# A change to a kernel

A Trainium2 kernel in raw Bass for eight cores. Each change is traced through the code before it is run; then its result is given, and at the end why.

## The inputs

From the reference program:

~~~python
D_MODEL = 1024
BATCH = 8
SEQ = 4096
DEPTH = 1
N_HEADS = 8
HEAD_DIM = 64
D_ATTN = N_HEADS * HEAD_DIM
BLOCK = 256
TOPK = 3
Q_CHUNK = 32
NUM_BUCKETS = 32
MAX_DISTANCE = 128
D_RNN = D_MODEL
RNN_BLOCKS = 16
RNN_BLOCK_DIM = D_RNN // RNN_BLOCKS
CONV_WIDTH = 4
LRU_C = 8.0
D_FF = 4 * D_MODEL
EPS = 1e-6
IN_SPLITS = (D_ATTN, D_ATTN, D_ATTN, D_RNN, D_RNN, D_MODEL, D_MODEL)
D_IN = sum(IN_SPLITS)
kernel_name = "hybrid_moba_rglru_gated_block"
def setup_inputs(seed: int = 0) -> dict:
    key = jax.random.key(seed)
    ks = jax.random.split(key, 20)
    L, D = DEPTH, D_MODEL
    nrm = lambda k, shape, s: jax.random.normal(k, shape, jnp.float32) * s
    u = jax.random.uniform(ks[13], (L, D_RNN), jnp.float32, minval=0.9, maxval=0.999)
    sa = u ** (1.0 / LRU_C)
    lam = jnp.log(sa) - jnp.log1p(-sa)
    return {
        "x": nrm(ks[0], (BATCH, SEQ, D), 1.0),
        "norm1_w": 1.0 + nrm(ks[1], (L, D), 0.02),
        "w_in": nrm(ks[2], (L, D, D_IN), D ** -0.5),
        "b_gate": nrm(ks[3], (L, 2, D), 0.1),
        "q_norm_w": 1.0 + nrm(ks[4], (L, HEAD_DIM), 0.02),
        "k_norm_w": 1.0 + nrm(ks[5], (L, HEAD_DIM), 0.02),
        "rel_bias": nrm(ks[6], (NUM_BUCKETS, N_HEADS), 0.2),
        "conv_w": nrm(ks[7], (L, CONV_WIDTH, D_RNN), CONV_WIDTH ** -0.5),
        "conv_b": nrm(ks[8], (L, D_RNN), 0.02),
        "w_rg_a": nrm(ks[9], (L, RNN_BLOCKS, RNN_BLOCK_DIM, RNN_BLOCK_DIM), RNN_BLOCK_DIM ** -0.5),
        "b_rg_a": nrm(ks[10], (L, D_RNN), 0.1),
        "w_rg_i": nrm(ks[11], (L, RNN_BLOCKS, RNN_BLOCK_DIM, RNN_BLOCK_DIM), RNN_BLOCK_DIM ** -0.5),
        "b_rg_i": nrm(ks[12], (L, D_RNN), 0.1),
        "lru_lambda": lam,
        "w_proj_attn": nrm(ks[14], (L, D_ATTN, D), D_ATTN ** -0.5),
        "w_proj_rnn": nrm(ks[15], (L, D_RNN, D), D_RNN ** -0.5),
        "w_out": nrm(ks[16], (L, D, D), D ** -0.5),
        "norm2_w": 1.0 + nrm(ks[17], (L, D), 0.02),
        "w_ff1": nrm(ks[18], (L, D, D_FF), D ** -0.5),
        "w_ff2": nrm(ks[19], (L, D_FF, D), D_FF ** -0.5),
    }
~~~

## The kernel

This version passes the check below. Parts that the changes do not touch are left out, as marked.

~~~python
import math
import heapq
import contextlib
import numpy as np
import ml_dtypes
import concourse.bass as bass
import concourse.mybir as mybir
from concourse.bass_utils import run_bass_kernel_spmd
F32 = mybir.dt.float32
BF16 = mybir.dt.bfloat16
AF = mybir.ActivationFunctionType
ALU = mybir.AluOpType
AX = mybir.AxisListType
S, D, NH, DH = 4096, 1024, 8, 64
DFF = 4096
NT, CH, NCH, TPC = 32, 512, 8, 4
NB = 16
EPS = 1e-6
NEG = -30000.0
NCORES = 8
class Op:
    __slots__ = ("eng", "fn", "reads", "writes", "dsem", "cost", "lat", "nbytes", "fam", "prio", "nowaw", "tag", "extra")
class Prog:
    ENGS = ("sync", "scalar", "vector", "gpsimd", "tensor")
    HOP = 120.0
    HOPT = 350.0
    FAMS = {"exp": (0,), "tanh": (0, 1), "gelu": (1,), "sqrt": (2,), "ln": (3,), "expln": (3,)}
    def __init__(self):
        self.ops = []
        self.regions = {}
        self.serial = 0
        self.bias = 0.0
        self.latest = {}
    def region(self, name, lo, hi):
        self.serial += 1
        self.regions[name] = (lo, hi, self.serial)
    def add(self, eng, fn, reads=(), writes=(), dsem=None, cost=100.0, lat=0.0, nbytes=0, fam=None, nowaw=False, tag="", extra=()):
        o = Op()
        o.extra = extra
        o.eng, o.fn, o.reads, o.writes, o.dsem = eng, fn, tuple(reads), tuple(writes), dsem
        o.cost, o.lat, o.nbytes, o.fam, o.nowaw, o.tag = cost, lat, nbytes, fam, nowaw, tag
        o.prio = len(self.ops) + self.bias
        self.ops.append(o)
        for k in o.writes:
            self.latest[k] = len(self.ops) - 1
        return len(self.ops) - 1
    def after(self, *keys):
        return tuple(self.latest[k] for k in keys)
# ... lines 49 to 198 left out
    WGAP = 700.0
# ... lines 200 to 241 left out
    def emit(self, nc, final_keys, filler=None):
# ... lines 243 to 249 left out
        def skip(j, i):
            return ops[j].eng == "tensor" and ops[i].eng == "tensor"
# ... lines 252 to 306 left out
        sems = {s: stack.enter_context(nc.semaphore(s.replace(":", "_"))) for s in names}
# ... lines 308 to 311 left out
        def run(ename, h):
            for i in order[ename]:
                for s, v in waits[i]:
                    h.wait_ge(sems[s], v)
                ins = ops[i].fn(h)
                if sig[i] is not None:
                    ins.then_inc(sems[sig[i][0]], 16 if ops[i].dsem is not None else 1)
            if ename == "sync":
                for s, v in fw.items():
                    h.wait_ge(sems[s], v)
# ... lines 322 to 324 left out
                def _(e):
                    run("sync", e)
                @block.scalar
                def _(e):
                    run("scalar", e)
                @block.vector
                def _(e):
                    run("vector", e)
                @block.gpsimd
                def _(e):
                    run("gpsimd", e)
                @block.tensor
                def _(e):
                    run("tensor", e)
def _t5_bucket(n):
    n = np.maximum(n, 0)
    nf = np.maximum(n, 1).astype(np.float32)
    large = 16 + (np.log(nf / np.float32(16)) / np.float32(math.log(8.0)) * np.float32(16)).astype(np.int32)
    large = np.minimum(large, 31)
    return np.where(n < 16, n, large)
def _host_consts():
    c = {}
    c["c_identb"] = np.eye(128, dtype=np.float32).astype(ml_dtypes.bfloat16)
    G = np.zeros((33, 384), np.float32)
# ... lines 349 to 357 left out
    E = np.zeros((16, S), np.float32)
# ... lines 359 to 376 left out
def build_nc():
    nc = bass.Bass("TRN2", target_bir_lowering=False)
    def dt_in(name, shape, dt=F32):
        return nc.dram_tensor(name, list(shape), dt, kind="ExternalInput").ap()
    def scr(name, shape, dt):
        return nc.dram_tensor(name, list(shape), dt, kind="Internal").ap()
# ... lines 383 to 393 left out
    qk_d = dt_in("qk_col", [128, 2])
    relb_d = dt_in("rel_bias", [32, NH])
    pvec_d = dt_in("pvec", [128, 8 * 11])
    cid_d = dt_in("c_identb", [128, 128], BF16)
# ... lines 398 to 401 left out
    outT_d = nc.dram_tensor("outT", [D, S], F32, kind="ExternalOutput").ap()
    scr_w = scr("scr_w", [NH, 384], F32)
    bt_s = scr("bt_s", [128, NH * 256], BF16)
    VW = 288
    q_s = scr("q_s", [NCH, 2, 128, 4, 256], BF16)
    k_s = scr("k_s", [NB, 128, 4, 256], BF16)
    v_s = scr("v_s", [128, NCH, NH, VW], BF16)
    t1_s = scr("t1_s", [NCH, 8, 128, 512], F32)
    rm_s = scr("rm_s", [NCH, 8, 128, 512], F32)
# ... lines 411 to 415 left out
    P = Prog()
# ... lines 417 to 419 left out
    peak = [0]
    def fsize(ap):
        n_ = 1
        for d_ in ap.shape[1:]:
            n_ *= d_
        return n_
    def alloc(name, shape, dtype):
        h = st[-1].enter_context(nc.sbuf_tensor("s_" + name, [128] + list(shape), dtype, align_bytes=64))
        esz = 4 if dtype == F32 else 2
        n_ = esz
        for s_ in shape:
            n_ *= s_
        lo = (cur[0] + 63) // 64 * 64
        cur[0] = lo + n_
        peak[0] = max(peak[0], cur[0])
        P.region(name, lo, lo + n_)
        full = (slice(None),) * (len(shape) + 1)
        return h[full]
    with root:
        banks = [root.enter_context(nc.psum_tensor("bank%d" % i, [128, 512], F32)) for i in range(8)]
        bankf = [b[:, :] for b in banks]
        bankb = [b[:, :].bitcast(BF16) for b in banks]
        def op(eng, meth, reads, writes, tag="", cost=None, **kw):
            lat = 0.0
            fam = None
            if eng == "tensor":
                nmov = fsize(kw["rhs"]) if "rhs" in kw else 128
                c_ = max(nmov / 2.4 + 2.6, 28.0)
                if "rhs" in kw and kw["rhs"].dtype == F32:
                    c_ *= 4
                lat = 170.0
            else:
                ref = kw.get("out", kw.get("ap", kw.get("in_")))
                nel = fsize(ref)
                src = kw.get("in_", kw.get("in0", None))
                ps = any(r[0] == "B" and len(r) == 2 for r in reads)
                if eng == "scalar":
                    nel = max(nel, fsize(src))
                    c_ = (nel + (172 if ps else 224)) / 1.2 + 10.0
                    for p_ in ("scale", "bias"):
                        if p_ in kw and not isinstance(kw[p_], (int, float)):
                            c_ += 90.0
                    lat = 90.0
                elif eng == "vector":
                    if meth == "tensor_reduce":
                        nel = fsize(src)
                    r_ = 1.0
                    if meth in ("tensor_copy", "tensor_scalar", "memset"):
                        if src is not None and src.dtype == BF16 and ref.dtype == BF16:
                            r_ = 0.5
                        elif not ps:
                            r_ = 0.5
                    if meth == "tensor_tensor_scan":
                        r_ = 2.1
                    if meth == "reciprocal":
                        r_ = 6.0
                    c_ = nel * r_ / 0.96 + (150.0 if ps else 130.0)
                    if meth == "scalar_tensor_tensor":
                        c_ += 50.0
                else:
                    c_ = nel * (1.8 if meth == "tensor_tensor" else 1.4) + 150.0
                    if kw.get("op", None) == ALU.pow:
                        c_ = nel * 170.0 + 400.0
                if eng == "scalar" and "func" in kw:
                    fam = {AF.Exp: "exp", AF.Tanh: "tanh", AF.Ln: "ln", AF.Sqrt: "sqrt", AF.Gelu_apprx_tanh: "gelu"}.get(kw["func"])
                    fam = kw.pop("fam", fam)
            if cost is not None:
                c_ = cost
            return P.add(eng, lambda e, m=meth, kw=kw: getattr(e, m)(**kw), reads, writes, cost=c_, lat=lat, fam=fam, tag=tag or (writes[0] if writes else ""))
        def dma(q, out, in_, dsem, reads, writes, nowaw=False, extra=()):
            esz = 4 if in_.dtype == F32 else 2
            nb = esz * in_.shape[0] * fsize(in_)
            return P.add(q, lambda e: e.dma_start(out=out, in_=in_), reads, writes, dsem=dsem,
                         cost=(1000.0 if q == "gpsimd" else 80.0), nbytes=nb, nowaw=nowaw, tag="dma:" + dsem, extra=extra)
        identb = alloc("identb", [128], BF16)
        pvec = alloc("pvec", [8, 11], F32)
        nwc = alloc("nwc", [8], F32)
        nsp = alloc("nsp", [8], F32)
        hbias = alloc("hbias", [8, 4], F32)
        tmp8 = alloc("tmp8", [8], F32)
        qkcol = alloc("qkcol", [2], F32)
        qkw = alloc("qkw", [1], F32)
        kmBD = alloc("kmBD", [4, 2, 16], BF16)
        mtab = alloc("mtab", [3, 16, 16], F32)
        onesf = alloc("onesf", [128], F32)
        BT = alloc("BT", [NH, 256], BF16)
        base2 = cur[0]
        st.append(contextlib.ExitStack())
        wx = [alloc("wx%d" % p, [8, 256], BF16) for p in range(4)]
        wy = [alloc("wy%d" % p, [8, 256], BF16) for p in range(4)]
        wbda = alloc("wbda", [8, 128], BF16)
        wbdi = alloc("wbdi", [8, 128], BF16)
        hstate = alloc("hstate", [16], F32)[:, 0:8]
        NR = 4
        xr = [alloc("xr%d" % i, [CH + 3], F32) for i in range(8)]
        endX = cur[0]
        st.append(contextlib.ExitStack())
        qc0 = alloc("qc0", [4, CH], BF16)
        kc0 = alloc("kc0", [4, CH], BF16)
        vc0 = alloc("vc0", [NH, VW], BF16)
        NPA = 4
        PTa = [alloc("PTa%d" % i, [CH], BF16) for i in range(NPA)]
        otma = alloc("otma", [4, 512], BF16)
        oTa = alloc("oTa", [4, CH], BF16)
        rcpa = alloc("rcpa", [4], F32)
        tabx = alloc("tabx", [NH], F32)
        Gs = alloc("Gs", [384], F32)
        wrow = alloc("wrow", [384], F32)
        Js = alloc("Js", [128], BF16)
        hk2 = alloc("hk2", [NH, 256], BF16)
        endA0 = cur[0]
        st.pop().close()
        cur[0] = endX
        RNAMES = (("cv", CH, F32), ("cvb", CH, BF16), ("rr", CH, F32), ("ii", CH, F32), ("aa", CH, F32), ("gq", CH, F32))
        cv, cvb, rr, ii, aa, gq = [[alloc("%s%d" % (nm, i), [n_], d_) for i in range(NR)] for nm, n_, d_ in RNAMES]
        endR = cur[0]
        assert endA0 <= endR
        NHB = 3
        hTb = [None] * 3
        for i in range(2):
            hTb[i] = alloc("hTb%d" % i, [TPC, 8, 128], BF16)
        NORN = 16
# ... lines 542 to 544 left out
        NXS, NHT = 4, 6
# ... lines 546 to 553 left out
        kst = [alloc("kstr%d" % i, [4, 256], BF16) for i in range(2)]
        vst = alloc("vst", [NH, VW], BF16)
        stat = alloc("stat", [4], F32)
        mhalf = alloc("mhalf", [16], F32)
# ... lines 558 to 560 left out
        hT = [alloc("hT%d" % i, [8, 128], BF16) for i in range(NHT)]
        pA_peak = cur[0]
        orn, wga, wgr, wpr = [], [], [], []
        tok_tiles = x_d.rearrange("(n p) d -> n p d", p=128)
        def load_x(t, extra=()):
            dma("sync", xs[t % NXS], tok_tiles[t], "x%d" % (t % NXS), [], ["xs%d" % (t % NXS)], extra=extra)
        dma("sync", identb, cid_d, "c0a", [], ["identb"])
        load_x(0)
        dma("sync", nw, nw_d, "c0b", [], ["nw"])
        for j in range(3):
            dma("gpsimd", wqkv[j], wqkv_d[j].rearrange("p (a b) -> p a b", a=8), "wqkv%d" % j, [], ["wqkv%d" % j], extra=P.after("xs%d" % j) if j else ())
            if j == 0:
                for t in range(1, NXS):
                    load_x(t)
        op("vector", "memset", [], ["mhalf"], ap=mhalf, constant=-0.5)
        dma("sync", qkcol, qk_d, "c0e", [], ["qkcol"])
        op("vector", "scalar_tensor_tensor", ["qkcol"], ["qkw"], out=qkw, in0=qkcol[:, 0:1], scalar=DH ** -0.5,
           in1=qkcol[:, 1:2], op0=ALU.mult, op1=ALU.mult)
        op("vector", "memset", [], ["kmBD"], ap=kmBD.rearrange("p a b c -> p (a b c)"), constant=0.0)
        op("vector", "memset", [], ["onesf"], ap=onesf, constant=1.0)
        op("vector", "memset", [], ["hstate"], ap=hstate, constant=0.0)
        for v_, vk in ((vc0, "vc0"), (vst, "vst")):
            op("gpsimd", "memset", [], [vk], ap=v_.rearrange("p a b -> p (a b)"), constant=1.0)
        def bias_table(late):
            op("vector", "memset", [], ["tabx"], ap=tabx[32:33, :], constant=NEG)
            dma("sync", tabx[0:32, :], relb_d, "c1a", [], ["tabx"], extra=late)
            dma("sync", Gs[0:33, :], cG_d, "c1b", [], ["Gs"], extra=late)
            dma("sync", Js, cJ_d, "c1c", [], ["Js"], extra=late)
        def bias_table1():
            b = tbank()
            op("tensor", "matmul", ["tabx", "Gs"], ["B%d" % b], out=bankf[b][0:8, 0:384], lhsT=tabx[0:33, :], rhs=Gs[0:33, :], start=True, stop=True)
            op("vector", "tensor_copy", ["B%d" % b], ["wrow"], out=wrow[0:8, :], in_=bankf[b][0:8, 0:384])
            dma("sync", scr_w, wrow[0:8, :], "c2", ["wrow"], ["scr_w"])
            dma("gpsimd", hk2, bass.AP(scr_w.tensor, 0, [[1, 128], [384, NH], [1, 256]]), "c3", ["scr_w"], ["hk2"])
        def bias_table2(g):
            b = rbank()
            op("tensor", "matmul", ["hk2", "Js"], ["B%d" % b], out=bankf[b], lhsT=Js, rhs=hk2[:, 2 * g:2 * g + 2, :].rearrange("p a b -> p (a b)"), start=True, stop=True)
            op("vector", "tensor_copy", ["B%d" % b], ["BT"], out=BT[:, 2 * g:2 * g + 2, :], in_=bankf[b].rearrange("p (a b) -> p a b", a=2, b=256))
        def ring(banks_):
            box = [0]
            def take():
                b = banks_[box[0] % len(banks_)]
                box[0] += 1
                return b
            return take
# ... lines 606 to 609 left out
        def FEn(t):
# ... lines 611 to 615 left out
            op("scalar", "activation", ["xs%d" % s], ["junk", "stat:%d" % sl], out=junk, in_=xs[s], func=AF.Square, scale=D ** -0.5, accum_out=stat[:, sl:sl + 1])
            op("gpsimd", "tensor_scalar", ["stat:%d" % sl], ["stat:%d" % sl], out=stat[:, sl:sl + 1], in0=stat[:, sl:sl + 1], scalar1=EPS, scalar2=None, op0=ALU.add)
            op("gpsimd", "tensor_tensor", ["stat:%d" % sl, "mhalf"], ["rstd:%d" % sl], out=rstd[:, sl:sl + 1], in0=stat[:, sl:sl + 1], in1=mhalf[:, 0:1], op=ALU.pow)
            op("vector", "scalar_tensor_tensor", ["xs%d" % s, "rstd:%d" % sl, "nw"], ["hb%d" % hi], out=hb[hi], in0=xs[s], scalar=rstd[:, sl:sl + 1],
               in1=nw, op0=ALU.mult, op1=ALU.mult)
# ... lines 621 to 628 left out
        def FEmm(t, j):
            hk = "hT%d" % (t % NHT)
            h_ = hT[t % NHT]
            b = abank()
            for dt_ in range(8):
                op("tensor", "matmul", [hk, "wqkv%d" % j], ["B%d" % b], tag="qkv", out=bankf[b], lhsT=h_[:, dt_, :],
                   rhs=wqkv[j][:, dt_, :], start=(dt_ == 0), stop=(dt_ == 7))
            return b
        def FEv(t):
            c, tl = t // TPC, t % TPC
            v_, vk = (vc0, "vc0") if c == 0 else (vst, "vst")
            b = FEmm(t, 2)
            op("scalar", "copy", ["B%d" % b], [vk], out=v_[:, :, 0:260].rearrange("p h (t e) -> p h t e", t=4)[:, :, tl, 0:64],
               in_=bankf[b].rearrange("p (a b) -> p a b", a=8, b=64))
            if tl == TPC - 1:
                dma("sync", v_s[:, c], v_, vk, [vk], ["v_s%d" % c])
        def FEp(t, j):
# ... lines 646 to 649 left out
            dst, dk = ((qa[s], "qa%d" % s), (ktm[s], "ktm%d" % s))[j]
            b = FEmm(t, j)
            op("scalar", "activation", ["B%d" % b], ["sq%d" % j], out=sq[j], in_=bankf[b], func=AF.Square, scale=DH ** -0.5)
            op("vector", "tensor_reduce", ["sq%d" % j], [sk], out=ss_, in_=sq[j].rearrange("p (a b) -> p a b", a=8, b=64), axis=AX.X, op=ALU.add)
            op("gpsimd", "tensor_scalar", [sk], [sk], out=ss_, in0=ss_, scalar1=EPS, scalar2=None, op0=ALU.add)
            op("gpsimd", "tensor_tensor", [sk, "mhalf"], [sk], out=ss_, in0=ss_, in1=mhalf[:, 0:8], op=ALU.pow)
            op("vector", "tensor_tensor", ["B%d" % b, sk], [dk], out=dst.rearrange("p (a b) -> p a b", a=8, b=64),
               in0=bankf[b].rearrange("p (a b) -> p a b", a=8, b=64), in1=ss_.unsqueeze(2).to_broadcast([128, 8, 64]), op=ALU.mult)
            g = (t // 2) % 2
            o_ = (t % 2) * 128
            nb_ = t // 2
            b = tbank()
            for hp in range(4):
                op("tensor", "transpose", [dk, "identb"], ["B%d" % b], out=bankb[b][:, hp * 128:(hp + 1) * 128], in_=dst[:, hp * 128:(hp + 1) * 128], identity=identb)
            src = bankb[b][:, 0:512].rearrange("p (a b) -> p a b", a=4, b=128)
            if c == 0:
                qk_, kk_, o_ = "qc0:%d" % t, "kc0:%d" % t, t * 128
                q_, k_ = qc0, kc0
            else:
                qk_, kk_ = "qstr%d" % g, "kstr%d" % g
                q_, k_ = qst[g], kst[g]
            if j == 0:
                op("vector", "tensor_copy", ["B%d" % b], [qk_], out=q_[:, :, o_:o_ + 128], in_=src)
                if t % 2 == 1 and c > 0:
                    dma("sync", q_s[c, nb_ % 2], q_, qk_, [qk_], ["q_s%d_%d" % (c, nb_ % 2)])
                return
            op("scalar", "activation", ["B%d" % b, "qkw"], [kk_], out=k_[:, :, o_:o_ + 128], in_=src, func=AF.Identity, scale=qkw)
            if t % 2 == 1:
                kks = [kk_] if c > 0 else ["kc0:%d" % (t - 1), kk_]
                k_ = k_ if c > 0 else kc0[:, :, (t - 1) * 128:(t + 1) * 128]
                dma("sync", k_s[nb_], k_, "kst%d" % g, kks, ["k_s%d" % nb_])
                if nb_ < NB - 1:
                    op("vector", "tensor_reduce", kks, ["kms"], out=kms, in_=k_, axis=AX.X, op=ALU.add)
                    for h2 in range(2):
                        op("vector", "tensor_scalar", ["kms"], ["kmBD:%d" % nb_], out=kmBD[h2 * 64:(h2 + 1) * 64, :, h2, nb_], in0=kms[h2 * 64:(h2 + 1) * 64, :],
                           scalar1=1.0 / 256, scalar2=None, op0=ALU.mult)
        def attention0():
            units = []
            n = [0]
            def unit(h, kt):
                def f():
                    hp, r0 = h // 2, (h % 2) * 64
                    q0 = kt * 128
                    nq = CH - q0
                    nb_ = min(256, nq)
                    pi = n[0] % NPA
                    n[0] += 1
                    op("tensor", "matmul", ["kc0:%d" % kt] + ["qc0:%d" % i for i in range(kt, 4)], ["B6"], tag="S0", out=bankf[6][:, 0:nq],
                       lhsT=kc0[r0:r0 + 64, hp, q0:q0 + 128], rhs=qc0[r0:r0 + 64, hp, q0:CH], start=True, stop=True)
                    op("vector", "tensor_tensor", ["B6", "BT"], ["B6"], tag="bias0", out=bankf[6][:, 0:nb_], in0=bankf[6][:, 0:nb_], in1=BT[:, h, 0:nb_], op=ALU.add)
                    op("scalar", "activation", ["B6"], ["PTa%d" % pi], out=PTa[pi][:, 0:nq], in_=bankf[6][:, 0:nq], func=AF.Exp, fam="expln")
                    for qt in range(kt, 4):
                        op("tensor", "matmul", ["PTa%d" % pi, "vc0"], ["B5"], tag="AV0", out=bankf[5][:, qt * 65:(qt + 1) * 65],
                           lhsT=PTa[pi][:, (qt - kt) * 128:(qt - kt + 1) * 128], rhs=vc0[:, h, kt * 65:(kt + 1) * 65], start=(kt == 0 and qt == 0),
                           stop=(kt == 3), skip_group_check=True)
                    if kt == 3:
                        o4 = bankf[5][:, 0:260].rearrange("p (a b) -> p a b", a=4, b=65)
                        op("vector", "reciprocal", ["B5"], ["rcpa"], out=rcpa, in_=o4[:, :, 64])
                        op("vector", "tensor_tensor", ["B5", "rcpa"], ["otma:%d" % h], out=otma[:, :, h * 64:(h + 1) * 64], in0=o4[:, :, 0:64],
                           in1=rcpa.unsqueeze(2).to_broadcast([128, 4, 64]), op=ALU.mult)
                return f
            def fin(qt):
                def f():
                    b = 5 + qt % 2
                    for g in range(4):
                        op("tensor", "transpose", ["otma:%d" % h for h in range(NH)] + ["identb"], ["B%d" % b], tag="oT0", out=bankb[b][:, g * 128:(g + 1) * 128],
                           in_=otma[:, qt, g * 128:(g + 1) * 128], identity=identb)
                    op("vector", "tensor_copy", ["B%d" % b], ["oTa:%d" % qt], out=oTa[:, :, qt * 128:(qt + 1) * 128],
                       in_=bankb[b][:, 0:512].rearrange("p (a b) -> p a b", a=4, b=128))
                    if qt == 3:
                        dma("sync", oT_s, oTa, "oTa", ["oTa:%d" % i for i in range(4)], ["oT_s"])
                return f
            return [unit(h, kt) for h in range(NH) for kt in range(4)] + [fin(qt) for qt in range(4)]
        wB = []
        for p in range(4):
# ... lines 725 to 729 left out
        def HLOAD(c):
            i = c % NHB
            dma("sync", hTb[i], h_s.rearrange("t p a b -> p t a b")[:, c * TPC:(c + 1) * TPC], "hTb%d" % i, ["h_s%d" % t for t in range(c * TPC, (c + 1) * TPC)], ["hTb%d" % i])
        def RNN(c, cts, bank):
            hk = ["hTb%d" % (c % NHB)]
            h_ = hTb[c % NHB]
            for ct in cts:
                r = ct % NR
                p = ct // 2
                o_ = (ct % 2) * 128
                bx, by = bank(), bank()
                for b, w_, wk in ((bx, wx[p], "wx%d" % p), (by, wy[p], "wy%d" % p)):
                    for dt_ in range(8):
                        op("tensor", "matmul", hk + [wk], ["B%d" % b], tag="xy", out=bankf[b], lhsT=w_[:, dt_, o_:o_ + 128], rhs=h_[:, :, dt_, :],
                           start=(dt_ == 0), stop=(dt_ == 7))
                if c == 0:
                    op("vector", "memset", [], ["xr%d:h" % ct], ap=xr[ct][:, 0:3], constant=0.0)
                else:
                    op("vector", "tensor_copy", ["xr%d:m" % ct], ["xr%d:h" % ct], out=xr[ct][:, 0:3], in_=xr[ct][:, CH:CH + 3])
# ... lines 749 to 752 left out
                for j in range(3):
                    op("vector", "scalar_tensor_tensor", ["xr%d:m" % ct, "xr%d:h" % ct, "pvec", "cv%d" % r], ["cv%d" % r], out=cv[r], in0=xr[ct][:, j:j + CH],
                       scalar=pvec[:, ct, j:j + 1], in1=cv[r], op0=ALU.mult, op1=ALU.add)
                op("gpsimd", "tensor_copy", ["cv%d" % r], ["cvb%d" % r], out=cvb[r], in_=cv[r])
        def RNN2(c, g, bank):
            cts = range(NR * g, NR * g + NR)
            for ct in cts:
                r = ct % NR
                ba, bi = bank(), bank()
                op("tensor", "matmul", ["cvb%d" % r, "wbda"], ["B%d" % ba], tag="ai", out=bankf[ba], lhsT=wbda[:, ct, :], rhs=cvb[r], start=True, stop=True)
                op("tensor", "matmul", ["cvb%d" % r, "wbdi"], ["B%d" % bi], tag="ai", out=bankf[bi], lhsT=wbdi[:, ct, :], rhs=cvb[r], start=True, stop=True)
                op("scalar", "activation", ["B%d" % ba, "hbias"], ["rr%d" % r], out=rr[r], in_=bankf[ba], func=AF.Tanh, scale=0.5, bias=hbias[:, ct, 0:1])
                op("scalar", "activation", ["B%d" % bi, "hbias"], ["ii%d" % r], out=ii[r], in_=bankf[bi], func=AF.Tanh, scale=0.5, bias=hbias[:, ct, 1:2])
            for ct in cts:
                r = ct % NR
                op("scalar", "activation", ["rr%d" % r, "nsp"], ["aa%d" % r], out=aa[r], in_=rr[r], func=AF.Exp, scale=nsp[:, ct:ct + 1], bias=nsp[:, ct:ct + 1])
                op("vector", "tensor_scalar", ["aa%d" % r], ["aa%d" % r], out=aa[r], in0=aa[r], scalar1=1.0, scalar2=None, op0=ALU.min)
                op("gpsimd", "tensor_tensor", ["aa%d" % r], ["rr%d" % r], out=rr[r], in0=aa[r], in1=aa[r], op=ALU.mult)
            for ct in cts:
                r = ct % NR
                op("scalar", "activation", ["rr%d" % r], ["rr%d" % r], out=rr[r], in_=rr[r], func=AF.Sqrt, scale=-0.25, bias=0.25)
            for ct in cts:
# ... lines 775 to 780 left out
                op("vector", "tensor_copy", ["ii%d" % r], ["hstate:%d" % ct], out=hstate[:, ct:ct + 1], in_=ii[r][:, CH - 1:CH])
                op("gpsimd", "tensor_tensor", ["ii%d" % r, "gq%d" % r], ["orn%d" % so], out=orn[so], in0=ii[r], in1=gq[r], op=ALU.mult)
        for t in range(4):
            FEn(t)
# ... lines 785 to 790 left out
        for t in range(4, NT):
# ... lines 792 to 795 left out
            FEv(t)
            if t % 2 == 0 and wB:
                w_, src, nm = wB.pop(0)
                dma("gpsimd", w_, src.rearrange("p (a b) -> p a b", a=8), nm, [], [nm], extra=P.after("hT%d" % (t % NHT)))
            if t == 6:
                late = P.after("hT%d" % (t % NHT))
# ... lines 802 to 806 left out
                op("vector", "tensor_scalar", ["tmp8"], ["nsp"], out=nsp, in0=tmp8, scalar1=-4.0, scalar2=None, op0=ALU.mult)
                for jj, src in enumerate((5, 6, 8, 9)):
                    op("vector", "tensor_scalar", ["pvec"], ["hbias"], out=hbias[:, :, jj], in0=pvec[:, :, src], scalar1=0.5, scalar2=None, op0=ALU.mult)
            if t == 5:
                bias_table(P.after("hT%d" % (t % NHT)))
# ... lines 812 to 853 left out
        def GA(c, m, bank):
# ... lines 855 to 862 left out
            if c == 0:
# ... lines 864 to 867 left out
                op("vector", "scalar_tensor_tensor", ["B%d" % b, "t1_%d" % s], ["t1_%d" % s], out=t1[s], in0=t1[s], scalar=1.0, in1=bankf[b], op0=ALU.add, op1=ALU.mult)
                if m % 2 == 1 and p < 2:
                    WPS(p + 2)
            dma("sync", t1_s[c, m], t1[s], "t1_%d" % s, ["t1_%d" % s], ["t1_s%d_%d" % (c, m)])
        def GR(c, m, bank):
            h_ = hTb[c % NHB]
            p, o_ = m // 2, (m % 2) * 128
            s = m % 2
            sos = [(c * 8 + i) % NORN for i in range(8)]
            b = bank()
            for dt_ in range(8):
                op("tensor", "matmul", ["hTb%d" % (c % NHB), "wgr%d" % p], ["B%d" % b], tag="gate", out=bankf[b], lhsT=wgr[p][:, dt_, o_:o_ + 128], rhs=h_[:, :, dt_, :],
                   start=(dt_ == 0), stop=(dt_ == 7))
            op("scalar", "activation", ["B%d" % b, "hbias"], ["t2_%d" % s], out=t2[s], in_=bankf[b], func=AF.Tanh, scale=0.5, bias=hbias[:, m, 3:4])
            b = bank()
            for kt in range(8):
                op("tensor", "matmul", ["orn%d" % sos[kt], "wpr%d" % p], ["B%d" % b], tag="pr", out=bankf[b], lhsT=wpr[p][:, kt, o_:o_ + 128],
                   rhs=orn[sos[kt]], start=(kt == 0), stop=(kt == 7))
            op("vector", "scalar_tensor_tensor", ["B%d" % b, "t2_%d" % s], ["t2_%d" % s], out=t2[s], in0=t2[s], scalar=1.0, in1=bankf[b], op0=ALU.add, op1=ALU.mult)
            if c == 0:
                dma("sync", t1x[s], t1_s[0, m], "t1x%d" % s, ["t1_s0_%d" % m], ["t1x%d" % s])
                op("gpsimd", "tensor_tensor", ["t2_%d" % s, "t1x%d" % s], ["mst%d" % s], out=mst[s], in0=t2[s], in1=t1x[s], op=ALU.add)
                dma("sync", mT_s[:, m, :], mst[s], "mst%d" % s, ["mst%d" % s], ["mT_s%d" % m])
                return
            dma("sync", rm_s[c, m], t2[s], "t2_%d" % s, ["t2_%d" % s], ["rm_s%d_%d" % (c, m)])
        wslab = [0]
        def WCAST(key):
            if wslab[0] < 16:
                i = wslab[0]
                dma("gpsimd", wff_s[i], wff_d[i], "wc%d" % (i % 4), [], ["wff_s%d" % i, "wcq%d" % (i % 4)], extra=P.after(key))
                wslab[0] += 1
        def WPS(p):
            dma("gpsimd", wps[p % 2], wpa_d.rearrange("p (k n) -> p k n", k=4)[:, :, p * 256:(p + 1) * 256], "wps%d" % (p % 2), [], ["wps%d" % (p % 2)])
        dma("sync", oTb, oT_s, "oTb", ["oT_s"], ["oTb"])
        for p in range(4):
            if p < 2:
                WPS(p)
            dma("gpsimd", wga[p], wr_d[2, p].rearrange("p (a b) -> p a b", a=8), "wga%d" % p, [], ["wga%d" % p])
        for p in range(4):
            dma("gpsimd", wgr[p], wr_d[3, p].rearrange("p (a b) -> p a b", a=8), "wgr%d" % p, [], ["wgr%d" % p])
            dma("gpsimd", wpr[p], wpr_d[p].rearrange("p (a b) -> p a b", a=8), "wpr%d" % p, [], ["wpr%d" % p])
        def stageB(s, g, between=None):
            if s + g > 0:
                RNN(s, range(NR * g, NR * g + NR), dbank)
            if g == 0 and 0 < s < NCH - 1:
                HLOAD(s + 1)
            for half in range(2):
# ... lines 915 to 922 left out
            if s == 1:
                if g == 0:
                    dma("gpsimd", wpo_s[:, 0:4 * D], wpa_d, "wc0", [], ["wpo_s0", "wcq0"], extra=P.after("orn8"))
                else:
                    dma("gpsimd", wpo_s[:, 4 * D:12 * D], wo_d, "wc1", [], ["wpo_s1", "wcq1"], extra=P.after("orn12"))
            elif s > 1:
                for _ in range(2):
# ... lines 930 to 939 left out
        mT = alloc("mT", [8, CH], BF16)
        kTr = [alloc("kTr0", [S], BF16)]
        sqt = [alloc("sqt%d" % i, [CH], F32) for i in range(2)]
        alloc("gap", [16], F32)
# ... lines 944 to 947 left out
        assert cur[0] <= endX, (cur[0], endX)
        qT = [alloc("qT%d" % i, [NH, CH], BF16) for i in (1, 0)][::-1]
        kTr.append(alloc("kTr1", [S], BF16))
        Vr = [alloc("Vr%d" % i, [NCH * VW], BF16) for i in range(2)]
        otm = alloc("otm", [4, 512], BF16)
        qp = alloc("qp", [4, CH], BF16)
        gm = alloc("gm", [NH, 16], F32)
        top8 = alloc("top8", [NH, 8], F32)
        m01 = alloc("m01", [NH, 16], F32)
        mskT = alloc("mskT", [CH], BF16)
        assert cur[0] <= endR, (cur[0], endR)
        NPT = 6
        PT = [alloc("PT%d" % i, [CH], BF16) for i in range(4)]
# ... lines 961 to 967 left out
        NRL = 2
# ... lines 969 to 971 left out
        NW = 4
        wsl = [alloc("wsl%d" % i, [4096], BF16) for i in range(2)]
        uT = alloc("uT", [16, CH], BF16)
        wsl += [alloc("wsl%d" % i, [4096], BF16) for i in (2, 3)]
        x1T += [alloc("x1T%d" % i, [CH], F32) for i in range(8, NX1)]
        oT[0] = alloc("oT0", [4, CH], BF16)
        rl.append(alloc("rl1", [CH], F32))
        t1r = [alloc("t1r%d" % i, [CH], F32) for i in range(2)]
        rmr = [alloc("rmr%d" % i, [CH], F32) for i in range(2)]
        p2_peak = cur[0]
        SB = [0, 1, 3]
        OB = [2, 4]
        DB = [5, 6, 7]
        sctr, octr, gctr, pctr, hctr = [0], [0], [0], [0], [0]
        def gbank():
            b = DB[gctr[0] % 3]
            gctr[0] += 1
            return b
        def QLOAD(c):
            s = c % 2
            ks = ["q_s%d_0" % c, "q_s%d_1" % c]
            if c > 1:
                for b in range(2):
                    dma("sync", qp[:, :, b * 256:(b + 1) * 256], q_s[c, b], "qp%d" % b, ks, ["qp:%d" % b])
            for h2 in range(2):
                for b in range(2):
                    dma("sync", qT[s].rearrange("p (a e) n -> p a e n", e=2)[0:64, :, h2, b * 256:(b + 1) * 256], q_s[c, b, h2 * 64:(h2 + 1) * 64],
                        "qT%d_%d%d" % (s, h2, b), ks, ["qT%d:%d%d" % (s, h2, b)])
        free3 = [False]
        def sbank(c):
            b = SB[sctr[0] % (3 if free3[0] else 2)]
            sctr[0] += 1
            return b
        def GM(c, tl):
            s = c % 2
            b = (c * TPC + tl) // 2
            if b >= 4:
                bk = sbank(c)
                for hp in range(4):
                    op("tensor", "matmul", ["qp:0", "qp:1"] + ["kmBD:%d" % i for i in range(b)] + ["kmBD"], ["B%d" % bk], tag="gm", out=bankf[bk][:, hp * 32:(hp + 1) * 32],
                       lhsT=qp[:, hp, tl * 128:(tl + 1) * 128], rhs=kmBD[:, hp, :, :].rearrange("p a b -> p (a b)"), start=True, stop=True)
                op("vector", "tensor_tensor", ["B%d" % bk, "mtab"], ["gm"], out=gm, in0=bankf[bk][:, 0:128].rearrange("p (a b) -> p a b", a=8, b=16),
                   in1=mtab[:, 0, b, :].unsqueeze(1).to_broadcast([128, 8, 16]), op=ALU.add)
                for h in range(NH):
                    op("vector", "max", ["gm"], ["top8:%d" % h], cost=150.0, out=top8[:, h, :], in_=gm[:, h, :])
                op("vector", "tensor_tensor", ["gm"] + ["top8:%d" % h for h in range(NH)], ["m01"], out=m01, in0=gm,
                   in1=top8[:, :, 2:3].to_broadcast([128, 8, 16]), op=ALU.is_lt)
                op("vector", "tensor_tensor", ["m01", "mtab"], ["maskb"], out=maskb.rearrange("p (a b) -> p a b", a=8), in0=m01,
                   in1=mtab[:, 1, b, :].unsqueeze(1).to_broadcast([128, 8, 16]), op=ALU.mult)
            else:
                op("vector", "tensor_copy", ["mtab"], ["maskb"], out=maskb.rearrange("p (a b) -> p a b", a=8),
                   in_=mtab[:, 2, b, :].unsqueeze(1).to_broadcast([128, 8, 16]))
            bk = sbank(c)
            op("tensor", "transpose", ["maskb", "identb"], ["B%d" % bk], out=bankb[bk][:, 0:128], in_=maskb, identity=identb)
            op("vector", "tensor_copy", ["B%d" % bk], ["mskT:%d" % tl], out=mskT[:, tl * 128:(tl + 1) * 128], in_=bankb[bk][:, 0:128])
            if tl == TPC - 1:
                for h in range(NH):
                    dma("sync", qT[s][64:80, h, :], mskT[h * 16:(h + 1) * 16, :], "mk%d" % h, ["mskT:%d" % i for i in range(TPC)], ["qT%d:m%d" % (s, h)])
        egeo = [None, None]
        kvuse = [[], []]
        def KVLOAD(c, h):
            s = hctr[0] % 2
            hctr[0] += 1
            n = c + 1
            g = min(c, 4)
            if egeo[s] != g and c > 1:
                egeo[s] = g
                dma("sync", kTr[s][64:80, :], cE_d[g], "cE%d" % s, [], ["kTr%d:E" % s])
            hn = PACK(c)
            ks = ["k_s%d" % i for i in range(2 * n)]
            used = tuple(kvuse[s])
            kvuse[s] = []
            for i in range(hn):
                r0 = ((h + i) % 2) * 64
                dma("sync", kTr[s][0:64, i * n * 512:(i + 1) * n * 512].rearrange("p (b n) -> p b n", n=256),
                    k_s.rearrange("b p a n -> p a b n")[r0:r0 + 64, (h + i) // 2, 0:2 * n], "kTr%d_%d" % (s, i), ks, ["kTr%d:%d" % (s, i)], nowaw=True, extra=used)
                dma("sync", Vr[s][:, i * n * VW:(i + 1) * n * VW].rearrange("p (b n) -> p b n", b=n), v_s[:, 0:n, h + i],
                    "Vr%d_%d" % (s, i), ["v_s%d" % i for i in range(n)], ["Vr%d:%d" % (s, i)], nowaw=True, extra=used)
            return s
        def PACK(c):
            return {1: 4, 2: 2, 3: 2}.get(c, 1)
        def attention(c):
            s = c % 2
            units = []
            box = {}
            def head(h):
                nk = 4 * c + 4
                hi = h % PACK(c)
                def unit(kt):
                    def f():
                        if kt == 0:
                            if hi == 0:
                                box["s"] = KVLOAD(c, h)
                            box["ob"] = OB[octr[0] % 2]
                            octr[0] += 1
                        ks = box["s"]
                        ob = box["ob"]
                        sb = sbank(c)
                        pi = pctr[0] % NPT
                        pctr[0] += 1
                        q0 = max(0, kt - 4 * c) * 128
                        nq = CH - q0
                        bias = None
                        if kt == 4 * c - 1:
                            bias = (0, 128, 128)
                        elif kt >= 4 * c:
                            bias = (q0, 0, min(256, nq))
                        v0 = (hi * (c + 1) + kt // 4) * VW + (kt % 4) * 65
                        qk = ["qT%d:%d0" % (s, h % 2), "qT%d:%d1" % (s, h % 2)]
                        kr = 64
                        if c > 1:
                            qk += ["qT%d:m%d" % (s, h), "kTr%d:E" % ks]
                            kr = 80
                        op("tensor", "matmul", ["kTr%d:%d" % (ks, hi)] + qk, ["B%d" % sb], tag="S", out=bankf[sb][:, 0:nq],
                           lhsT=kTr[ks][0:kr, hi * nk * 128 + kt * 128:hi * nk * 128 + (kt + 1) * 128], rhs=qT[s][0:kr, h, q0:CH], start=True, stop=True)
                        if bias is not None:
                            qb, b0, nb_ = bias
                            sl_ = bankf[sb][:, qb - q0:qb - q0 + nb_]
                            op("vector", "tensor_tensor", ["B%d" % sb, "BT"], ["B%d" % sb], tag="bias", out=sl_, in0=sl_, in1=BT[:, h, b0:b0 + nb_], op=ALU.add)
                        op("scalar", "activation", ["B%d" % sb], ["PT%d" % pi], out=PT[pi][:, 0:nq], in_=bankf[sb][:, 0:nq], func=AF.Exp, fam="expln")
                        for qt in range(q0 // 128, 4):
                            last = op("tensor", "matmul", ["PT%d" % pi, "Vr%d:%d" % (ks, hi)], ["B%d" % ob], tag="AV", out=bankf[ob][:, qt * 65:(qt + 1) * 65],
                               lhsT=PT[pi][:, qt * 128 - q0:(qt + 1) * 128 - q0], rhs=Vr[ks][:, v0:v0 + 65], start=(kt == 0 and qt == 0),
                               stop=(kt == nk - 1), skip_group_check=True)
                        if kt == nk - 1:
                            kvuse[ks].append(last)
                            o4 = bankf[ob][:, 0:260].rearrange("p (a b) -> p a b", a=4, b=65)
                            op("vector", "reciprocal", ["B%d" % ob], ["rcp"], out=rcp, in_=o4[:, :, 64])
                            op("vector", "tensor_tensor", ["B%d" % ob, "rcp"], ["otm:%d" % h], out=otm[:, :, h * 64:(h + 1) * 64], in0=o4[:, :, 0:64],
                               in1=rcp.unsqueeze(2).to_broadcast([128, 4, 64]), op=ALU.mult)
                    return f
                return [((CH - max(0, kt - 4 * c) * 128) / 2.4 + 120.0, unit(kt)) for kt in range(nk)]
            units.append((0.0, lambda: QLOAD(c)))
            if c > 1:
                units += [(100.0, lambda tl=tl: GM(c, tl)) for tl in range(TPC)]
            for h in range(NH):
                units += head(h)
            def fin(qt):
                def f():
                    bk = sbank(c)
                    for g in range(4):
                        op("tensor", "transpose", ["otm:%d" % h for h in range(NH)] + ["identb"], ["B%d" % bk], tag="oT", out=bankb[bk][:, g * 128:(g + 1) * 128],
                           in_=otm[:, qt, g * 128:(g + 1) * 128], identity=identb)
                    op("vector", "tensor_copy", ["B%d" % bk], ["oT%d:%d" % (s, qt)], out=oT[s][:, :, qt * 128:(qt + 1) * 128],
                       in_=bankb[bk][:, 0:512].rearrange("p (a b) -> p a b", a=4, b=128))
                return f
# ... lines 1118 to 1121 left out
        def WLOAD():
            i = wctr[0]
            if i >= NCH * 16:
                return
            wctr[0] += 1
            s = i % NW
            dma("sync", wsl[s], wff_s[i % 16], "wsl%d" % s, ["wff_s%d" % (i % 16)], ["wsl%d" % s])
        def gating(c):
            s = c % 2
            def unit(m):
                def f():
                    r = m % 2
                    ta, tk, ra, rk = t1r[r], "t1r%d" % r, rmr[r], "rmr%d" % r
                    dma("sync", ta, t1_s[c, m], tk, ["t1_s%d_%d" % (c, m)], [tk])
                    dma("sync", ra, rm_s[c, m], rk, ["rm_s%d_%d" % (c, m)], [rk])
                    b = gbank()
                    for kt in range(4):
                        op("tensor", "matmul", ["oT%d:%d" % (s, i) for i in range(4)] + ["wpa"], ["B%d" % b], tag="pa", out=bankf[b], lhsT=wpa[:, kt, m * 128:(m + 1) * 128],
                           rhs=oT[s][:, kt, :], start=(kt == 0), stop=(kt == 3))
                    op("vector", "scalar_tensor_tensor", ["B%d" % b, tk], [tk], out=ta, in0=ta, scalar=1.0, in1=bankf[b], op0=ALU.add, op1=ALU.mult)
                    op("gpsimd" if m % 2 == 0 else "vector", "tensor_tensor", [tk, rk], ["mT:%d" % m], out=mT[:, m, :], in0=ta, in1=ra, op=ALU.add)
                return f
            return [(870.0, unit(m)) for m in range(8)]
        def outproj(c):
            def unit(dt_):
                def f():
                    xi = (c * 8 + dt_) % NX1
                    xk = "x1T%d" % xi
                    dma("sync", x1T[xi], xT_d[dt_ * 128:(dt_ + 1) * 128, c * CH:(c + 1) * CH], "xl%d" % xi, [], [xk])
                    b = gbank()
                    for kt in range(8):
                        op("tensor", "matmul", ["mT:%d" % i for i in range(8)] + ["wo:0", "wo:1"], ["B%d" % b], tag="op", out=bankf[b], lhsT=wo[:, kt, dt_ * 128:(dt_ + 1) * 128],
                           rhs=mT[:, kt, :], start=(kt == 0), stop=(kt == 7))
                    op("vector", "scalar_tensor_tensor", ["B%d" % b, xk], [xk], out=x1T[xi], in0=bankf[b], scalar=0.5, in1=x1T[xi], op0=ALU.mult, op1=ALU.add)
                    if dt_ == 0:
                        op("scalar", "activation", [xk], ["ss"], out=ss, in_=x1T[xi], func=AF.Square, scale=D ** -0.5)
                    else:
                        q_ = dt_ % 2
                        op("scalar", "activation", [xk], ["sqt%d" % q_], out=sqt[q_], in_=x1T[xi], func=AF.Square, scale=D ** -0.5)
                        op("vector" if dt_ == 7 else "gpsimd", "tensor_tensor", ["sqt%d" % q_, "ss"], ["ss"], out=ss, in0=ss, in1=sqt[q_], op=ALU.add)
                    if dt_ == 7:
                        b2 = gbank()
                        op("tensor", "matmul", ["ss", "onesf"], ["B%d" % b2], tag="nrm", out=bankf[b2], lhsT=onesf, rhs=ss, start=True, stop=True)
                        op("scalar", "activation", ["B%d" % b2], ["rs2"], out=rs2, in_=bankf[b2], func=AF.Ln, bias=EPS)
                        op("scalar", "activation", ["rs2"], ["rs2"], out=rs2, in_=rs2, func=AF.Exp, scale=-0.5, fam="expln")
                        for d2 in range(8):
                            xj = (c * 8 + d2) % NX1
                            op("vector", "scalar_tensor_tensor", ["x1T%d" % xj, "rs2", "nwc"], ["h2T:%d" % d2], out=h2T[:, d2, :], in0=x1T[xj], scalar=nwc[:, d2:d2 + 1],
                               in1=rs2, op0=ALU.mult, op1=ALU.mult)
                return f
# ... lines 1172 to 1174 left out
        def W1(c, half):
            def unit(f_):
                def f():
                    if f_ % 4 == 0:
                        WLOAD()
                    s = wuse[0] % NW
                    if f_ % 4 == 3:
                        wuse[0] += 1
                    w_ = wsl[s].rearrange("p (a b) -> p a b", a=8)
                    b = gbank()
                    r = rctr[0] % NRL
                    rctr[0] += 1
                    for dt_ in range(8):
                        op("tensor", "matmul", ["h2T:%d" % dt_, "wsl%d" % s], ["B%d" % b], tag="W1", out=bankf[b], lhsT=w_[:, dt_, (f_ % 4) * 128:(f_ % 4 + 1) * 128],
                           rhs=h2T[:, dt_, :], start=(dt_ == 0), stop=(dt_ == 7))
                    op("scalar", "activation", ["B%d" % b], ["rl%d" % r], out=rl[r], in_=bankf[b], func=AF.Relu)
                    op("gpsimd" if f_ % 3 == 2 else "vector", "tensor_tensor", ["rl%d" % r], ["uT:%d" % f_], out=uT[:, f_, :], in0=rl[r], in1=rl[r], op=ALU.mult)
                return f
            return [(1730.0, unit(f_)) for f_ in range(16)]
        def W2(c, half):
            def unit(dt_):
                def f():
                    if dt_ % 2 == 0:
                        WLOAD()
                    s = wuse[0] % NW
                    if dt_ % 2 == 1:
                        wuse[0] += 1
                    w_ = wsl[s].rearrange("p (a b c) -> p a b c", a=2, b=16)
                    xi = (c * 8 + dt_) % NX1
                    xk = "x1T%d" % xi
                    b = gbank()
                    for f_ in range(16):
                        op("tensor", "matmul", ["uT:%d" % f_, "wsl%d" % s], ["B%d" % b], tag="W2", out=bankf[b], lhsT=w_[:, dt_ % 2, f_, :],
                           rhs=uT[:, f_, :], start=(f_ == 0), stop=(f_ == 15))
                    op("vector", "tensor_tensor", ["B%d" % b, xk], [xk], out=x1T[xi], in0=bankf[b], in1=x1T[xi], op=ALU.add)
                    if half == 1:
                        dma("sync", outT_d[dt_ * 128:(dt_ + 1) * 128, c * CH:(c + 1) * CH], x1T[xi], "xs%d" % xi, [xk], ["out%d_%d" % (c, dt_)])
                return f
# ... lines 1213 to 1217 left out
        def KVLOAD(c, h):
            return first.pop() if first else kv1(c, h)
        wpo = wpo_s.rearrange("p (a b) -> p a b", a=12)
        def early():
            for i in range(2):
                dma("sync", mT[:, 4 * i:4 * i + 4, :], mT_s[:, 4 * i:4 * i + 4, :], "mT%d" % i, ["mT_s%d" % m for m in range(4 * i, 4 * i + 4)], ["mT:%d" % m for m in range(4 * i, 4 * i + 4)])
                dma("sync", wo[:, 4 * i:4 * i + 4, :], wpo[:, 4 + 4 * i:8 + 4 * i, :], "wo", ["wpo_s1"], ["wo:%d" % i])
# ... lines 1225 to 1229 left out
        def gate1u(m):
            def f():
                GR(NCH - 1, m, gbank7)
                if m == 7:
                    free3[0] = True
            return f
        dense = []
        marks = {}
        def extend(us):
            dense.extend(us)
# ... lines 1240 to 1286 left out
        def fill(e, b):
            return e.matmul(out=bankf[b], lhsT=ones, rhs=ones.unsqueeze(1).to_broadcast([128, 4, 128]), start=True, stop=True)
# ... lines 1289 to 1294 left out
    def f(a):
        return np.ascontiguousarray(np.asarray(a, dtype=np.float32))
    def ktile(w, cols):
        k, n = w.shape
        return np.ascontiguousarray(w.reshape(k // 128, 128, n // cols, cols).transpose(2, 1, 0, 3)).reshape(n // cols, 128, (k // 128) * cols)
# ... lines 1300 to 1324 left out
    qk = np.stack([f(inputs["q_norm_w"][0]), f(inputs["k_norm_w"][0])], axis=1)
# ... lines 1326 to 1334 left out
def kernel(**inputs):
    x = np.asarray(inputs["x"], dtype=np.float32)
    shared = _prep_inputs(inputs)
    nc = build_nc()
    in_maps = []
    for i in range(NCORES):
        m = dict(shared)
        m["x"] = np.ascontiguousarray(x[i])
        m["xT"] = np.ascontiguousarray(x[i].T)
        in_maps.append(m)
    res = run_bass_kernel_spmd(nc, in_maps, core_ids=list(range(NCORES)))
    return np.stack([np.ascontiguousarray(np.asarray(r["outT"], dtype=np.float32).T) for r in res.results], axis=0)
~~~

## The check

Each version is built for the chip and then run in the instruction-level simulator with its race detector on. The run must end, and the outputs must be finite and agree with the reference within bounds. A version can fail by a data race, a semaphore race, a deadlock, NaN or inf, wrong values, a read of memory that it has not written, or a refusal by the build. The simulator fills memory that was never written with NaN and refuses most reads of bytes that still belong to an earlier tile.

## Change 1, to the kernel above

~~~diff
--- before.py
+++ after.py
@@ -514,7 +514,7 @@
         xr = [alloc("xr%d" % i, [CH + 3], F32) for i in range(8)]
         endX = cur[0]
         st.append(contextlib.ExitStack())
-        qc0 = alloc("qc0", [4, CH], BF16)
+        qc0 = alloc("qc0", [NH, CH], BF16)
         kc0 = alloc("kc0", [4, CH], BF16)
         vc0 = alloc("vc0", [NH, VW], BF16)
         NPA = 4
@@ -579,6 +579,8 @@
         op("vector", "memset", [], ["kmBD"], ap=kmBD.rearrange("p a b c -> p (a b c)"), constant=0.0)
         op("vector", "memset", [], ["onesf"], ap=onesf, constant=1.0)
         op("vector", "memset", [], ["hstate"], ap=hstate, constant=0.0)
+        for h2 in range(2):
+            op("vector", "memset", [], ["qc0:z"], ap=qc0.rearrange("p (a e) n -> p a e n", e=2)[(1 - h2) * 64:(2 - h2) * 64, :, h2, :], constant=0.0)
         for v_, vk in ((vc0, "vc0"), (vst, "vst")):
             op("gpsimd", "memset", [], [vk], ap=v_.rearrange("p a b -> p (a b)"), constant=1.0)
         def bias_table(late):
@@ -668,6 +670,11 @@
             else:
                 qk_, kk_ = "qstr%d" % g, "kstr%d" % g
                 q_, k_ = qst[g], kst[g]
+            if j == 0 and c == 0:
+                for h2 in range(2):
+                    op("vector", "tensor_copy", ["B%d" % b, "qc0:z"], [qk_], out=q_.rearrange("p (a e) n -> p a e n", e=2)[h2 * 64:(h2 + 1) * 64, :, h2, o_:o_ + 128],
+                       in_=src[h2 * 64:(h2 + 1) * 64])
+                return
             if j == 0:
                 op("vector", "tensor_copy", ["B%d" % b], [qk_], out=q_[:, :, o_:o_ + 128], in_=src)
                 if t % 2 == 1 and c > 0:
@@ -688,14 +695,14 @@
             n = [0]
             def unit(h, kt):
                 def f():
-                    hp, r0 = h // 2, (h % 2) * 64
+                    hp = h // 2
                     q0 = kt * 128
                     nq = CH - q0
                     nb_ = min(256, nq)
                     pi = n[0] % NPA
                     n[0] += 1
                     op("tensor", "matmul", ["kc0:%d" % kt] + ["qc0:%d" % i for i in range(kt, 4)], ["B6"], tag="S0", out=bankf[6][:, 0:nq],
-                       lhsT=kc0[r0:r0 + 64, hp, q0:q0 + 128], rhs=qc0[r0:r0 + 64, hp, q0:CH], start=True, stop=True)
+                       lhsT=kc0[:, hp, q0:q0 + 128], rhs=qc0[:, h, q0:CH], start=True, stop=True)
                     op("vector", "tensor_tensor", ["B6", "BT"], ["B6"], tag="bias0", out=bankf[6][:, 0:nb_], in0=bankf[6][:, 0:nb_], in1=BT[:, h, 0:nb_], op=ALU.add)
                     op("scalar", "activation", ["B6"], ["PTa%d" % pi], out=PTa[pi][:, 0:nq], in_=bankf[6][:, 0:nq], func=AF.Exp, fam="expln")
                     for qt in range(kt, 4):
@@ -990,6 +997,9 @@
         def QLOAD(c):
             s = c % 2
             ks = ["q_s%d_0" % c, "q_s%d_1" % c]
+            if c == 1:
+                for h in range(0, NH, 4):
+                    op("vector", "memset", [], ["qT%d:m%d" % (s, i) for i in range(h, h + 4)], ap=qT[s][64:80, h:h + 4, :].rearrange("p a b -> p (a b)").bitcast(F32), constant=0.0)
             if c > 1:
                 for b in range(2):
                     dma("sync", qp[:, :, b * 256:(b + 1) * 256], q_s[c, b], "qp%d" % b, ks, ["qp:%d" % b])
@@ -1034,7 +1044,7 @@
             hctr[0] += 1
             n = c + 1
             g = min(c, 4)
-            if egeo[s] != g and c > 1:
+            if egeo[s] != g:
                 egeo[s] = g
                 dma("sync", kTr[s][64:80, :], cE_d[g], "cE%d" % s, [], ["kTr%d:E" % s])
             hn = PACK(c)
@@ -1077,11 +1087,8 @@
                         elif kt >= 4 * c:
                             bias = (q0, 0, min(256, nq))
                         v0 = (hi * (c + 1) + kt // 4) * VW + (kt % 4) * 65
-                        qk = ["qT%d:%d0" % (s, h % 2), "qT%d:%d1" % (s, h % 2)]
-                        kr = 64
-                        if c > 1:
-                            qk += ["qT%d:m%d" % (s, h), "kTr%d:E" % ks]
-                            kr = 80
+                        qk = ["qT%d:%d0" % (s, h % 2), "qT%d:%d1" % (s, h % 2), "qT%d:m%d" % (s, h), "kTr%d:E" % ks]
+                        kr = 80
                         op("tensor", "matmul", ["kTr%d:%d" % (ks, hi)] + qk, ["B%d" % sb], tag="S", out=bankf[sb][:, 0:nq],
                            lhsT=kTr[ks][0:kr, hi * nk * 128 + kt * 128:hi * nk * 128 + (kt + 1) * 128], rhs=qT[s][0:kr, h, q0:CH], start=True, stop=True)
                         if bias is not None:
~~~

### Trace

1. Hunks in order.
- H1: `qc0` grows from [4, CH] to [NH, CH] bf16, inside the overlay bounded by `assert endA0 <= endR`.
- H2: two vector memsets zero half the partitions of each head slot of `qc0`, key `qc0:z`.
- H3: for j == 0, c == 0, two half-partition copies from bank `b` into `qc0`, key `qc0:t`.
- H4: `r0` is dropped; the S0 matmul into B6 contracts 128 rows, `rhs=qc0[:, h, q0:CH]`.
- H5: `QLOAD(1)` zeroes `qT[1][64:80]` through an fp32 view, keys `qT1:m0` to `qT1:m7`.
- H6: `KVLOAD` loads `kTr[s][64:80]` from `cE_d[g]` at c == 1 too, semaphore `cE%d`.
- H7: the S matmul uses kr = 80 and reads the m and E keys for every c.

2. Does the overlay still fit? Both sides start at `endX`. Attention side, bytes per partition: qc0 8192, kc0 4096, vc0 8·288·2 = 4608, PTa 4096, otma 4096, oTa 4096, rcpa 16 padded to 64, tabx 32 padded to 64, Gs 1536, wrow 1536, Js 256, hk2 4096. Running sums: 8192, 12288, 16896, 20992, 25088, 29184, 29248, 29312, 30848, 32384, 32640, 36736. RNN side: five fp32 names × 4 × 2048 = 40960, plus cvb 4096 = 45056. The shared alignment pad after `endX` is under 64 bytes. 36736 < 45056, so the assert holds, and `cur[0] = endX` leaves later addresses unchanged.

3. Who writes each byte of `qc0`? The view `p (a e) n -> p a e n`, e=2, gives slot h = 2a + e.
- Memset h2=0: partitions 64:128, slots 0, 2, 4, 6. Memset h2=1: partitions 0:64, slots 1, 3, 5, 7. Each covers all 512 columns.
- Copy h2=0: partitions 0:64, even slots. Copy h2=1: partitions 64:128, odd slots. Columns are `o_ = t * 128`: 0:128 at t=0, 128:256, 256:384, and 384:512 at t=3.
The four pieces are disjoint and together fill 128 × 8 × 512. The shapes agree: out [64, 4, 128], `src[h2*64:(h2+1)*64]` [64, 4, 128]. Start partitions 0 and 64 match on both sides; a PSUM read and SBUF write on vector is legal.

4. Are the values right? Transpose `hp` of `dst[:, hp*128:(hp+1)*128]` puts head 2hp on partitions 0:64 and head 2hp+1 on 64:128. For h=0, `kc0[:, 0]` holds heads 0 and 1, and slot 0 holds q0 over zeros, so the sum is k0·q0 + k1·0. For h=3, hp=1: zeros over q3, which gives k3·q3. For h=7, hp=3, likewise. The zero-multiplied half of `kc0` is written by `out=k_[:, :, o_:o_ + 128]` on all 128 partitions under `kc0:t`, which S0 lists as `"kc0:%d" % kt`. The extra products are finite keys times zero.

5. Is S0 ordered after the zeros? S0 reads `qc0:kt..3` and not `qc0:z`. Both copies list `"qc0:z"` as a read and write `qc0:t`, so the chain is memset, copy, matmul. Each key now has two writers, with `nowaw` at its default False. A write-after-write edge makes the second writer cover the first; `kmBD:%d` is written in two halves in the same shape. The dependency code (deps, schedule, emit) is left out. On the printed lines every link is declared under a key.

6. Is the later reuse of these bytes safe? `qc0` now spans offsets 0 to 8192, the bytes of cv0 to cv3; kc0 and vc0 shift by 4096. `P.region(name, lo, lo + n_)` records the new extents from the shape, and the new keys have the form `qc0:suffix`, as `qc0:%d` and `xr%d:h` do. The memsets precede the copies, which precede S0, so the last accessor of `qc0` is still S0. No DMA read `qc0` at c == 0, since `q_s` needs `c > 0`; the early `return` removes nothing.

7. H5 operand. `qT[s]` is [NH, CH] bf16 with s = 1. For h=0 and h=4, `[64:80, h:h+4, :]` is 2048 contiguous bf16, or 1024 fp32 words, at byte offsets 0 and 4096 of a 64-byte-aligned tensor. The Trainium skill, "SBUF — State Buffer", requires a start at a multiple of the element size, and 4096 is one. The start partition is 64, with 16 partitions. The two trips write all eight m keys that H7 reads. The q DMAs write partitions 0:64 only, so they do not overlap. At c=3 the mask DMAs rewrite `qT1:m%d` under the same keys that c=1's matmuls now read, which declares the write-after-read.

8. Earlier tenants of `qT[1]`. The comprehension over (1, 0) allocates `qT1` first and the reversal puts it at index 1, so name and index agree. The memset has no reads, and its order against phase-one tensors rests on the region `qT1`, reached through a `qT1:` key. That is the handle the q DMAs carry for the same byte range. The memset waits on nothing that c=1's attention produces, so the printed lines show no cycle.

9. H6 by hand. c=1: g=1, `PACK(1)` = 4, loads at h=0 and h=4, `hctr` 0 and 1, slots 0 and 1; `egeo` goes from None to 1 on both, two new DMAs. c=2: g=2, both reload, after c=1's readers of `kTr%d:E`. c=4 sets 4; c=5 to 7 skip. Is index 1 inside `cE_d`? Indices 2 to 4 pass already, so it is. The wrapper `first.pop() if first else kv1(c, h)` hands out a hoisted load; its call is left out. A hoisted (1, 0) call now issues the E load as well, beside k DMAs that write `kTr0` at the same point.

10. Columns at c=1: nk=8, hi 0 to 3, the last slice is 3·1024 + 7·128 = 3968 to 4096, inside S and inside the E DMA's full row. Rows 64:80 contribute E·0. `E = np.zeros((16, S), np.float32)` starts finite; the fill of `cE_d[1]` is left out, and any finite content yields zero. At c=1 blocks 2 and 3 have at most 3 past blocks, equal to TOPK, so no mask is due, as kr = 64 assumed.

11. Semaphores. `cE0` and `cE1` each gain one DMA of 16. The Trainium skill, "DMA: Bandwidth & Descriptors", warns that two DMAs in flight on one semaphore can satisfy each other's wait. The c=2 load writes `kTr%d:E` without `nowaw` and follows the c=1 matmuls, which wait for the first load at 16. One DMA is in flight per semaphore.

12. PSUM. S0 moves from row tiles at 0 and 64 to the full array, one matmul with start and stop into B6, each followed by the declared `bias0` and Exp accesses. S at c=1 takes the K=80 form from partition 0. Banks and flags are untouched.

13. Weighing. No fault follows from the printed lines: the space fits, every new read has a writer under its key, and the added products are zero. The riskiest new access is S0's read of the zeroed halves of `qc0` without naming `qc0:z`; it is closed by `["B%d" % b, "qc0:z"], [qk_]` on both copies. Next comes the `qT1` memset over reused bytes, tied to its region by key. The forecast is a pass, with a data race the likeliest alternative.

Verdict before the run: it passes the check (chance of passing: 80 in 100).

### Result

The version passed the check. It also gave the right result on a Trainium2 chip.

## Why change 1 passed

A near version failed with a data race:

~~~text
RaceCondition: Serialization hazard (Pool instruction with Q7 core 4 writing SBUF partitions 64-79 then Pool instruction with Q7 core 0 writing SBUF partitions 64-79): the earlier instruction is Pool instruction #446 and engine Pool is only synchronized with Pool instructions through #442 when the current instruction issues; two Q7 cores both reading, or both writing, the same 16 SBUF partitions at the same time can corrupt data and hang the Pool engine (seen on trn2 hardware). Make the Pool engine wait for the earlier instruction's completion before it issues the current one.
Earlier instruction:
[cut]
~~~

From that version to this one:

~~~diff
--- before.py
+++ after.py
@@ -1000,5 +1000,5 @@
             if c == 1:
                 for h in range(0, NH, 4):
-                    op("gpsimd", "memset", [], ["qT%d:m%d" % (s, i) for i in range(h, h + 4)], ap=qT[s][64:80, h:h + 4, :], constant=0.0)
+                    op("vector", "memset", [], ["qT%d:m%d" % (s, i) for i in range(h, h + 4)], ap=qT[s][64:80, h:h + 4, :].rearrange("p a b -> p (a b)").bitcast(F32), constant=0.0)
             if c > 1:
                 for b in range(2):
~~~

The most exposed new instruction is the memset of `qT[s][64:80, h:h + 4, :]` in `QLOAD`. It holds because it is issued as `op("vector", "memset", ...)`, where no Q7 core is involved.

The near version issued it on `gpsimd`. The message reports Q7 core 4 and then Q7 core 0 writing partitions 64-79, with the earlier instruction #446 and Pool synchronized only through #442. The message is cut, so the pair is not named. The later one is likely the 16-partition memset on core 0, and #446 is likely a 128-partition Pool op on another tensor. The memset declares no reads and only `qT%d:m%d` keys, so nothing in them demands a wait on an op whose tensor shares no bytes with `qT1`.

The deciding rule comes from the message: two cores must not both read, or both write, the same 16 partitions at once.

The other printed `gpsimd` compute ops span all 128 partitions, so each core likely stays on its own 16. The zeroed halves of `qc0` are ordered by `["B%d" % b, "qc0:z"], [qk_]`. The near version on a chip: not run.

The trace in hindsight. Steps 3 to 5 decided the `qc0` half, and steps 7 and 10 the 80-row matmul. Step 7 checked the memset's size, alignment and keys but did not ask why the engine matters; step 13 ranked that memset second, for reused bytes, which is not the hazard the near version met. Steps 5, 6, 8 and 11 rested on the left-out dependency code, and steps 9 and 10 on the unseen hoisted load and the fill of `cE_d[1]`. The pass with the race detector on settles those ordering doubts for the simulated run, and the correct chip result shows that the added products spoiled nothing.

To carry over. When a change adds a `gpsimd` op on a partition slice that does not start at 0, such as 64:80, check whether it waits for the neighbouring Pool instructions that read or write those partitions as it does, even in other tensors. The same memset on `vector` needed no such wait here.
